# A change to a kernel

A Trainium2 kernel in raw Bass. Each change is traced through the code before it is run; then its result is given, and at the end why.

## The inputs

From the reference program:

~~~python
D_MODEL = 1024
BATCH = 1
SEQ = 512
DEPTH = 1
DEC_BATCH = 8
DEC_SEQ = 1
PAST_LEN = 4096
PAGE_SIZE = 128
HD = 64
NSA_H = D_MODEL // 128
NSA_KV = 2
NSA_R = NSA_H // NSA_KV
CMP_BLOCK = 64
N_SELECT = 16
WINDOW = 512
FOX_H = D_MODEL // 128
MEM_H = 4
N_MEM = 256
BR_W = NSA_H * HD
MEM_HD = BR_W // MEM_H
N_BRANCH = 3
ROT_DIM = HD // 4
ROPE_THETA = 500000.0
Q_BLOCK = 128
SLC_Q_BLOCK = 64
EPS = 1e-6
NEG = -1e30
BIG = 1e4
TINY = 1e-30
KV_W = NSA_KV * HD
COL_SIZES = (
    BR_W,
    2 * KV_W,
    2 * KV_W,
    2 * KV_W,
    3 * NSA_H,
    BR_W,
    BR_W,
    2 * BR_W,
    FOX_H,
    BR_W,
    BR_W,
    BR_W,
    N_BRANCH * D_MODEL,
)
N_IN = sum(COL_SIZES)
kernel_name = 'nsa_fox_memory_gated_hybrid_step'
_drawn_inputs = setup_inputs
def setup_inputs(seed: int = 0) -> dict:
    key = jax.random.key(seed)
    ks = jax.random.split(key, 24)
    f32 = jnp.float32
    n_pages = PAST_LEN // PAGE_SIZE
    n_used = DEC_BATCH * n_pages
    n_pool = n_used + max(1, n_used // 4)
    win_buf = min(WINDOW, PAST_LEN)
    def nrm(k, shape, scale=1.0):
        return scale * jax.random.normal(k, shape, f32)
    perm = jax.random.permutation(ks[8], n_pool)[:n_used]
    return {
        'x_prompt': nrm(ks[0], (BATCH, SEQ, D_MODEL)),
        'x_sample': nrm(ks[1], (DEC_BATCH, DEC_SEQ, D_MODEL)),
        'cache_nsa_cmp': nrm(ks[2], (DEPTH, n_pool, PAGE_SIZE, 2, NSA_KV, HD)),
        'cache_nsa_slc': nrm(ks[3], (DEPTH, n_pool, PAGE_SIZE, 2, NSA_KV, HD)),
        'state_nsa_win': nrm(ks[4], (DEPTH, DEC_BATCH, win_buf, 2, NSA_KV, HD)),
        'cache_fox_kv': nrm(ks[5], (DEPTH, n_pool, PAGE_SIZE, 2, FOX_H, HD)),
        'cache_fox_logf': jax.nn.log_sigmoid(3.0 + nrm(ks[6], (DEPTH, n_pool, PAGE_SIZE, FOX_H))),
        'cache_mem_kv': nrm(ks[7], (DEPTH, DEC_BATCH, N_MEM, 2, MEM_H, MEM_HD)),
        'page_table': perm.reshape(DEC_BATCH, n_pages).astype(jnp.int32),
        'mem_prompt': nrm(ks[9], (BATCH, N_MEM, D_MODEL)),
        'g_pre': 1.0 + nrm(ks[10], (DEPTH, D_MODEL), 0.1),
        'g_post': 1.0 + nrm(ks[11], (DEPTH, D_MODEL), 0.1),
        'g_mem': 1.0 + nrm(ks[12], (DEPTH, D_MODEL), 0.1),
        'w_in': nrm(ks[13], (DEPTH, D_MODEL, N_IN), D_MODEL ** -0.5),
        'b_fgate': jax.random.uniform(ks[14], (DEPTH, FOX_H), f32, 1.0, 4.0),
        'w_mem_kv': nrm(ks[15], (DEPTH, D_MODEL, 2 * BR_W), D_MODEL ** -0.5),
        'w_cmp1': nrm(ks[16], (DEPTH, 2, CMP_BLOCK, HD, HD), (CMP_BLOCK * HD) ** -0.5),
        'w_cmp2': nrm(ks[17], (DEPTH, 2, HD, HD), HD ** -0.5),
        'pe_cmp': nrm(ks[18], (DEPTH, 2, CMP_BLOCK, HD), 0.1),
        'w_branch': nrm(ks[19], (DEPTH, N_BRANCH, BR_W, D_MODEL), BR_W ** -0.5),
        'w_out': nrm(ks[20], (DEPTH, D_MODEL, D_MODEL), D_MODEL ** -0.5),
    }
def setup_inputs(seed=0):
    import zlib
    import numpy as np
    out = dict(_drawn_inputs(seed))
    spreads = {}
    factors = {}
    for name, (base, spread) in spreads.items():
        noise = np.random.default_rng([zlib.crc32(name.encode()), seed]).standard_normal(out[name].shape)
        drawn = base * np.exp(spread * noise) if base else spread * noise
        out[name] = __import__('jax').numpy.asarray(drawn.astype(out[name].dtype))
    for name, factor in factors.items():
        out[name] = (out[name] * factor).astype(out[name].dtype)
    return out
~~~

## The kernel

This version passes the check below. Parts that the changes do not touch are left out, as marked.

~~~python
from contextlib import ExitStack
import numpy as np
import concourse.bass as bass
from concourse import mybir
F32 = mybir.dt.float32
I32 = mybir.dt.int32
U32 = mybir.dt.uint32
ACT = mybir.ActivationFunctionType
ALU = mybir.AluOpType
AX = mybir.AxisListType.X
P = 128
D = 1024
DC = D // P
T = 512
NT = T // P
NB = 8
TT = T + NB
TH = TT // 2
HD = 64
H = 8
G = 2
R = H // G
# ... lines 23 to 26 left out
CB = 64
NBLK = PAGES * P // CB
# ... lines 29 to 39 left out
M_CMP, M_SLC, M_WIN, M_FK, M_FV, M_ALL = 0, 256, 512, 768, 1280, 1792
# ... lines 41 to 44 left out
AT, at = {}, 0
# ... lines 46 to 54 left out
        self.dup, self.chunks, self.last = dup, chunks, last
# ... lines 56 to 61 left out
    half = 8
# ... lines 63 to 98 left out
    for br in range(3):
# ... lines 100 to 103 left out
def compress(k):
    nc, ps, wait = k.nc, k.ps, k.wait
    UP = 2 * PAGES
    UNITS = NB * PAGES // UP
    with ExitStack() as cx:
        sb, sem = k.makers(cx)
        w1 = sb("c_w1", [P, 2, CB, P])
        page = [sb(f"c_page{i}", [P, UP + (i == 0), 256]) for i in range(2)]
        table_in, w2_in, pe_in = sem("c_table_in"), sem("c_w2_in"), sem("c_pe_in")
        w_in = [sem(f"c_w_in{v}") for v in range(2)]
# ... lines 114 to 116 left out
        pe_summed, z_done, e_done, inverted, h_done = (sem("c_" + n) for n in ("pe_summed", "z_done", "e_done", "inverted", "h_done"))
# ... lines 118 to 122 left out
        hp = [ps[i][:, 0:4 * (UP + 1 - i)].rearrange("p (v g n) -> p v g n", v=2, g=2) for i in range(2)]
        w1_d = k.w_cmp1[0]
        k.prime(*page_free, z_done, h_done, blocks_done, blocks_out)
        with nc.Block() as block:
            def load_pages(queue, i, s):
                wait(queue, page_free[s], i)
# ... lines 129 to 134 left out
            def _(sp):
# ... lines 136 to 139 left out
                for v in range(2):
                    for half in range(2):
                        rows = slice(64 * half, 64 * half + 64)
                        sp.dma_start(w1[rows, v, :, rows], w1_d[v]).then_inc(w_in[v], 16)
# ... lines 144 to 169 left out
            def _(te):
                def products(i, s):
                    wait(te, page_in[s], i * (16 * UP) + 16 * UP)
                    wait(te, z_done, i * 4 + 2 * s - 2 if s else i * 4)
                    rows = page[s][:, :, :].rearrange("p n (v g d) -> p v d g n", v=2, g=2)
                    for v in range(2):
                        if isinstance(i, int) and i == 0 and s == 0:
                            wait(te, w_in[v], 32)
# ... lines 178 to 181 left out
                def second_layer(i, s):
                    wait(te, h_done, i * 2 + s + 1)
# ... lines 184 to 203 left out
            def _(ve):
                wait(ve, page_free[0], 1)
                nc.vector.tensor_copy(k.pebias[:, :], hp[0][:, :, 0, UP]).then_inc(pe_summed, 1)
                wait(ve, pe_summed, 1)
                with ve.Fori(0, UNITS // 2) as i:
                    for s in range(2):
                        wait(ve, page_free[s], i + 1)
                        wait(ve, h_done, i * 2 + s)
                        for v in range(2):
                            nc.vector.tensor_scalar(z[:, v], hp[s][:, v, :, 0:UP], k.pebias[:, v:v + 1], None, ALU.add).then_inc(z_done, 1)
                        wait(ve, e_done, i * 4 + 2 * s + 1)
                        nc.vector.tensor_scalar_add(ez[:, :, :, :], ez[:, :, :, :], 1.0).then_inc(e_done, 1)
                        wait(ve, e_done, i * 4 + 2 * s + 2)
# ... lines 217 to 222 left out
                        last.then_inc(h_done, 1)
            @block.scalar
            def _(sc):
                def exponentials(i, s):
                    wait(sc, z_done, i * 4 + 2 * s + 2)
                    wait(sc, h_done, i * 2 + s)
                    nc.scalar.activation(ez[:, :, :, :], z[:, :, :, :], ACT.Exp, scale=-1.0).then_inc(e_done, 1)
# ... lines 230 to 246 left out
def forget(k):
    nc, ps = k.nc, k.ps
    with ExitStack() as cx:
        sb, sem = k.makers(cx)
        logf = sb("g_logf", [P, 2, P * H])
        rows = sb("g_rows", [P, 2, H, P])
# ... lines 253 to 311 left out
def norm(k):
    nc, ps = k.nc, k.ps
    with ExitStack() as cx:
        sb, sem = k.makers(cx)
# ... lines 316 to 380 left out
def project(k):
    nc, ps = k.nc, k.ps
# ... lines 383 to 420 left out
    RING, STG = 2, 3
    with ExitStack() as cx:
        sb, sem = k.makers(cx)
# ... lines 424 to 426 left out
        w_in = [sem(f"p_w_in{i}") for i in range(RING)]
# ... lines 428 to 433 left out
        def place(ch):
# ... lines 435 to 457 left out
        with nc.Block() as block:
            @block.sync
            def _(sp):
                for i, ld in enumerate(loads):
# ... lines 462 to 464 left out
                    sp.dma_start(ring[i % RING][:, :, 0:ld.w], src.rearrange("(c p) n -> p c n", p=P)).then_inc(w_in[i % RING], 16)
            @block.tensor
            def _(te):
                def product(ch):
                    te.wait_ge(w_in[ch.load % RING], 16 * (ch.load // RING + 1))
# ... lines 470 to 486 left out
                def turn(ch):
# ... lines 488 to 493 left out
                    flat = src if ch.mem else src.rearrange("p i n -> p (i n)")
                    for t in range(NM // P if ch.mem else NT):
                        last = nc.tensor.transpose(tp[:, t * P:(t + 1) * P], flat[:, t * P:(t + 1) * P], k.ident)
                    if not ch.mem:
                        last = nc.tensor.transpose(tsp[0:NB, 0:P], flat[:, T:TT], k.ident)
# ... lines 499 to 515 left out
            def _(sc):
                def copies(ch):
                    for g in range(2):
                        sc.wait_ge(dup_done, 2 * (ch.dup_no - 1) + g + 1)
                        for i in range(2):
                            last = nc.scalar.activation(halves(k.fm[:, ch.dup + g, :])[:, i, :], rp[i][:, 0:TH], ACT.Copy)
# ... lines 522 to 547 left out
            def _(ve):
# ... lines 549 to 558 left out
                def row(ch):
# ... lines 560 to 563 left out
                    else:
                        nc.vector.tensor_copy(k.row[:, :, ch.turn:ch.turn + P], tp[:, :].rearrange("p (t n) -> p t n", t=NT)).then_inc(placed, 1)
                        nc.vector.tensor_copy(k.srow[:, ch.turn:ch.turn + P], tsp[0:NB, 0:P]).then_inc(placed, 1)
                for n in range(len(chunks) + 2):
                    if 1 <= n <= len(chunks) and chunks[n - 1].rope:
# ... lines 569 to 574 stand in the diff
        sb, sem = k.makers(cx)
        e8 = sb("a_e8", [H, TT])
        m8 = sb("a_m8", [H, TT])
        bf = sb("a_bf", [H, 1])
        lrow = sb("a_lrow", [P, NT, H])
        qs = sb("a_qs", [P, 8, NB])
        gsig = sb("a_gsig", [24, TT])
# ... lines 582 to 585 left out
            sem("a_" + n) for n in ("qs_done", "q_up", "lrow_done", "lrow_out", "cum_done", "gate_row",
                                    "gate_out", "new_done", "pool_zero", "qdup_done", "last"))
        with nc.Block() as block:
            @block.sync
# ... lines 590 to 595 stand in the diff
                        (rows(k.o_mem_p), k.mrow[:, :, :]),
                        (k.o_cmp_s, k.srow[:, M_CMP:M_CMP + 256]), (k.o_slc_s, k.srow[:, M_SLC:M_SLC + 256]),
                        (k.o_win_s[:, WIN - 1, :], k.srow[:, M_WIN:M_WIN + 256]), (k.o_fkv_s, k.srow[:, M_FK:M_ALL]),
# ... lines 599 to 604 stand in the diff
                sp.wait_ge(out_done, 16 * (len(outs) + 2))
            @block.vector
            def _(ve):
                ve.wait_ge(b_in, 16)
# ... lines 609 to 619 left out
                nc.vector.tensor_scalar(qs[:, :, :], k.fm[:, K_Q:K_Q + 8, T:TT], SCALE, None, ALU.mult).then_inc(qs_done, 1)
                nc.vector.tensor_scalar(k.qf[:, :, :], k.fm[:, K_FQ:K_FQ + 4, T:TT].rearrange("p c b -> p b c"), SCALE, None, ALU.mult)
                nc.vector.tensor_scalar(k.mq[:, :, :], k.fm[:, K_MQ:K_MQ + 4, T:TT].rearrange("p c b -> p b c"), MSCALE, None, ALU.mult)
# ... lines 623 to 636 left out
                for q in range(2):
                    src = ps[5][:, q * 32:(q + 1) * 32].rearrange("p (c b) -> p b c", c=4)
                    nc.vector.tensor_copy(k.qd[:, :, :].rearrange("p b (c q) -> p q b c", q=2)[:, q], src)
                    for g in range(2):
                        rows = slice(64 * g, 64 * g + 64)
                        nc.vector.tensor_copy(k.qg[rows, :, 4 * g:4 * g + 4].rearrange("p b (c q) -> p q b c", q=2)[:, q],
                                              src[rows, :, 2 * g:2 * g + 2])
                ve.wait_ge(new_done, 1)
                ve.wait_ge(pool_zero, 2)
# ... lines 646 to 652 stand in the diff
                nc.vector.tensor_tensor(k.snew[0:NB, 0, :, :], k.snew[0:NB, 0, :, :],
                                        k.slrow[:, :].unsqueeze(1).to_broadcast([NB, NB, H]), ALU.subtract)
            @block.scalar
            def _(sc):
                sc.wait_ge(va, 3)
                nc.scalar.activation(e8[:, :], m8[:, :], ACT.Exp).then_inc(vb, 1)
                nc.scalar.activation(gsig[:, :], k.gate[:, :], ACT.Exp, scale=-1.0).then_inc(vc, 1)
                sc.wait_ge(va, 4)
# ... lines 661 to 672 stand in the diff
                nc.tensor.transpose(ps[1][0:NB, 0:H], k.logf[:, T:TT], k.ident[0:H, 0:H]).then_inc(row_done, 1)
                te.wait_ge(row_out, 1)
                for t in range(NT):
# ... lines 676 to 681 stand in the diff
                    nc.tensor.transpose(ps[3][:, t * 24:(t + 1) * 24], gsig[:, t * P:(t + 1) * P], k.ident[0:24, 0:24])
# ... lines 683 to 688 stand in the diff
                                            qs[:, 0:4, :].rearrange("p c b -> p (c b)"), start=True, stop=True)
                last.then_inc(dup_done, 1)
                for br in range(3):
# ... lines 692 to 705 stand in the diff
        hv = sb("b_hv", [P, H, 2, NT])
        kp = sb("b_kp", [P, G, 2, NT])
# ... lines 708 to 746 stand in the diff
                    last = nc.tensor.matmul(ps[1 + half][:, 0:8], k.w2d[rows, 0, :], hid[rows, 0, :], start=True, stop=True)
                last.then_inc(kp_done, 1)
                te.wait_ge(hv_done, 4)
                nc.tensor.matmul(ps[3][0:64, 0:HD], hv[:, :, :, :].rearrange("p h a t -> p (h a t)"), k.w2d[:, 1, 0:HD],
                                 start=True, stop=True).then_inc(v_done, 1)
                te.wait_ge(kp_out, 2)
                for t in range(NT):
                    for h in range(H):
                        c, rows = h // 2, slice(64 * (h % 2), 64 * (h % 2) + 64)
                        last = nc.tensor.matmul(ps[1 + h % 2][:, (t * 4 + c) * 8:(t * 4 + c + 1) * 8], k.fm[rows, K_Q + c, t * P:(t + 1) * P],
# ... lines 757 to 763 left out
                te.wait_ge(vbd_done, 1)
                for t in range(NT):
                    if t >= 2:
                        te.wait_ge(o_out, t - 1)
                    nc.tensor.matmul(ps[6 + t % 2][:, :], pt[:, t, :], vbd[:, :, :].rearrange("p h d -> p (h d)"),
                                     start=True, stop=True).then_inc(o_done, 1)
            @block.scalar
            def _(sc):
                sc.wait_ge(z_done, 2)
                nc.scalar.activation(ez[:, :, :], z[:, :, :], ACT.Exp, scale=-1.0).then_inc(e_done, 1)
                sc.wait_ge(x_step, 2)
# ... lines 775 to 781 stand in the diff
                nc.vector.tensor_scalar_add(ez[:, :, :], ez[:, :, :], 1.0).then_inc(step, 1)
                ve.wait_ge(step, 1)
                nc.vector.reciprocal(ez[:, :, :], ez[:, :, :]).then_inc(step, 1)
# ... lines 785 to 791 stand in the diff
                        src = hid[rows, 1, g * NT:(g + 1) * NT].unsqueeze(1).to_broadcast([64, R, NT])
                        nc.vector.tensor_copy(hv[rows, g * R:(g + 1) * R, half, :], src).then_inc(hv_done, 1)
                ve.wait_ge(kp_done, 1)
                for half in range(2):
                    nc.vector.tensor_copy(kp[:, :, half, :], ps[1 + half][:, 0:8].rearrange("p (g t) -> p g t", g=2)).then_inc(kp_out, 1)
                ve.wait_ge(v_done, 1)
                nc.vector.tensor_tensor(vbd[:, :, :], ps[3][0:64, 0:HD].unsqueeze(1).to_broadcast([64, H, HD]),
                                        k.headrow[0:64, :].unsqueeze(2).to_broadcast([64, H, HD]), ALU.mult).then_inc(vbd_done, 1)
# ... lines 800 to 814 left out
                nc.vector.tensor_reduce(den[:, :, :], s[:, :, :, :], AX, ALU.add).then_inc(step, 1)
                ve.wait_ge(step, 3)
                nc.vector.tensor_scalar(den[:, :, :], den[:, :, :], TINY, None, ALU.max).then_inc(step, 1)
                ve.wait_ge(step, 4)
# ... lines 819 to 822 left out
                nc.vector.tensor_copy(pt[:, :, :], ps[5][0:64, :].rearrange("p (t n) -> p t n", t=NT)).then_inc(pt_out, 1)
                for t in range(NT):
                    ve.wait_ge(o_done, t + 1)
                    gate = k.grow[:, t, 0:H].unsqueeze(2).to_broadcast([P, H, HD])
                    nc.vector.tensor_tensor(k.o[:, t, 0:BRW].rearrange("p (h d) -> p h d", h=H),
                                            ps[6 + t % 2][:, :].rearrange("p (h d) -> p h d", h=H), gate, ALU.mult).then_inc(o_out, 1)
def sample_compressed(k):
    nc, ps = k.nc, k.ps
    NG = NB * G
    with ExitStack() as cx:
        sb, sem = k.makers(cx)
        s = sb("s_s", [R, NG, NBLK])
        m, den = sb("s_m", [R, NG]), sb("s_den", [R, NG])
        pt = sb("s_pt", [64, NB, 2, R])
        flat = sb("s_flat", [1, NG * NBLK])
        imp, imp2 = sb("s_imp", [NG, NBLK]), sb("s_imp2", [NG, NBLK])
        mx = sb("s_mx", [NG, 16])
        ix = sb("s_ix", [NG, 16], U32)
        ixf = sb("s_ixf", [NG, 16])
        tab_i = sb("s_tab_i", [NG, PAGES], I32)
        tab_f = sb("s_tab_f", [NG, PAGES])
        tab = sb("s_tab", [NG, PAGES, 2])
        hot = sb("s_hot", [NG, 16, NBLK])
        first = sb("s_first", [NG, 16])
        firstT = sb("s_firstT", [16, NG])
        spread = sb("s_spread", [16, NG, 8])
        rowf = sb("s_rowf", [P, NG * 8])
        s_done, x, exp_done, imp_done, imp_out, imp_in, tab_in, t, first_turned, spread_done, rows_done, p_turned, pt_out, o_done, top = (
            sem("s_" + n) for n in ("s_done", "x", "exp_done", "imp_done", "imp_out", "imp_in", "tab_in", "t",
                                    "first_turned", "spread_done", "rows_done", "p_turned", "pt_out", "o_done", "top"))
        with nc.Block() as block:
            @block.sync
            def _(sp):
# ... lines 856 to 863 stand in the diff
                    for g in range(G):
                        n = b * G + g
                        for half in range(2):
                            rows = slice(64 * half, 64 * half + 64)
# ... lines 868 to 873 stand in the diff
                                     start=True, stop=True).then_inc(imp_done, 1)
                for b in range(NB):
                    for half in range(2):
# ... lines 877 to 882 stand in the diff
                        rows = slice(32 * g, 32 * g + 32)
                        for half in range(2):
# ... lines 885 to 892 stand in the diff
            @block.scalar
            def _(sc):
                sc.wait_ge(x, 4)
                nc.scalar.activation(s[:, :, :], s[:, :, :], ACT.Exp).then_inc(exp_done, 1)
            @block.gpsimd
            def _(pool):
                pass
            @block.vector
            def _(ve):
                wide = lambda a: a[:, :].unsqueeze(2).to_broadcast([R, NG, NBLK])
                ve.wait_ge(s_done, 1)
                for half in range(2):
                    nc.vector.tensor_copy(s[:, :, :].rearrange("p n (b a) -> p a n b", a=2)[:, half],
                                          ps[half][0:R, :].rearrange("p (n b) -> p n b", n=NG)).then_inc(x, 1)
# ... lines 907 to 917 left out
                for i in range(2):
                    nc.vector.tensor_copy(flat[0:1, 512 * i:512 * i + 512], ps[2 + i][0:1, :]).then_inc(imp_out, 1)
                ve.wait_ge(tab_in, 16 * NG)
# ... lines 921 to 924 left out
                nc.vector.tensor_tensor(tab[:, :, :], tab_f[:, :].unsqueeze(2).to_broadcast([NG, PAGES, 2]),
                                        k.blkrow[0:NG, :].rearrange("p (n a) -> p n a", a=2), ALU.add).then_inc(t, 1)
                ve.wait_ge(p_turned, 1)
                nc.vector.tensor_copy(pt[:, :, :, :], ps[4][0:64, 0:NB * 2 * R].rearrange("p (b a r) -> p b a r", b=NB, a=2)).then_inc(pt_out, 1)
                ve.wait_ge(imp_in, 16)
                nc.vector.max(out=mx[:, 0:8], in_=imp[:, :]).then_inc(top, 1)
                ve.wait_ge(top, 1)
                nc.vector.max_index(out=ix[:, 0:8], in_max=mx[:, 0:8], in_values=imp[:, :]).then_inc(top, 1)
                nc.vector.match_replace(out=imp2[:, :], in_to_replace=mx[:, 0:8], in_values=imp[:, :], imm_value=NEG).then_inc(top, 1)
# ... lines 934 to 940 left out
                nc.vector.tensor_tensor(hot[:, :, :], ixf[:, :].unsqueeze(2).to_broadcast([NG, 16, NBLK]),
                                        k.blk[0:NG, :].unsqueeze(1).to_broadcast([NG, 16, NBLK]), ALU.is_equal).then_inc(top, 1)
                ve.wait_ge(top, 7)
                ve.wait_ge(t, 3)
                nc.vector.tensor_tensor(hot[:, :, :], hot[:, :, :],
                                        tab[:, :, :].rearrange("p n a -> p (n a)").unsqueeze(1).to_broadcast([NG, 16, NBLK]), ALU.mult).then_inc(top, 1)
# ... lines 947 to 949 left out
                nc.vector.tensor_copy(firstT[:, :], ps[2][0:16, 0:NG]).then_inc(top, 1)
                ve.wait_ge(top, 9)
                nc.vector.tensor_tensor(spread[:, :, :], firstT[:, :].unsqueeze(2).to_broadcast([16, NG, 8]),
                                        k.jmask[0:16, :].unsqueeze(1).to_broadcast([16, NG, 8]), ALU.mult).then_inc(spread_done, 1)
                ve.wait_ge(rows_done, 1)
                nc.vector.tensor_scalar(rowf[:, :], ps[3][:, 0:NG * 8], k.lcol, None, ALU.add).then_inc(top, 1)
# ... lines 956 to 960 left out
def attention(k, name, pairs, units, keys, vwide, loops, addresses, mask, forget_sums, place):
    nc, ps, wait = k.nc, k.ps, k.wait
    U = len(units)
    with ExitStack() as cx:
        sb, sem = k.makers(cx)
        q, kk = ([sb(f"{name}_{n}{i}", [P, T]) for i in range(2)] for n in "qk")
        hs = [sb(f"{name}_hs{i}", [H, 2, P]) for i in range(2)]
        hsel = sb(name + "_hsel", [H, H, P])
        e = [sb(f"{name}_e{i}", [P, T]) for i in range(4)]
        pt = [sb(f"{name}_pt{i}", [P, T]) for i in range(2)]
        nm, su, rc = sb(name + "_nm", [P, U]), sb(name + "_su", [P, U]), sb(name + "_rc", [P, U])
        staged, s_done, m_done, e_done, turned, pt_out, o_done, rc_done, o_out, gr_done = (
            sem(name + "_" + n) for n in ("staged", "s_done", "m_done", "e_done", "turned", "pt_out", "o_done", "rc_done", "o_out", "gr_done"))
# ... lines 974 to 994 left out
        k.prime(e_done, turned, by=4)
        k.prime(s_done, by=U + 1)
        with nc.Block() as block:
# ... lines 998 to 1002 left out
            def _(pool):
                def body(it, idx, final):
# ... lines 1005 to 1007 left out
                    nc.gpsimd.tensor_copy(q[turn][:, :].unsqueeze(1), k.fm[:, bass.ds(qc, 1), 0:T]).then_inc(staged, 1)
# ... lines 1009 to 1016 left out
            def _(te):
                def scores(it, turn, u):
# ... lines 1019 to 1022 left out
                    wait(te, e_done, it * U + u - 3)
# ... lines 1024 to 1029 left out
                def body(it, idx, final):
                    _, _, vc, vstep = addresses(idx)
                    def values(u):
                        rows, t = units[u]
                        n = keys(t)
                        wait(te, e_done, it * U + u + 1)
# ... lines 1036 to 1064 left out
            def _(ve):
# ... lines 1066 to 1076 left out
                def body(it, idx, final):
# ... lines 1078 to 1088 left out
                    for u in range(U):
# ... lines 1090 to 1094 left out
                        wait(ve, e_done, it * U + u + 1)
# ... lines 1096 to 1103 left out
                        nc.vector.tensor_copy(pt[u % 2][:, 0:keys(t)], ps[2 + u % 2][:, 0:keys(t)]).then_inc(pt_out, 1)
# ... lines 1105 to 1114 left out
            def _(sc):
                def body(it, idx, final):
                    for u, (rows, t) in enumerate(units):
                        wait(sc, m_done, it * U + u + 1)
                        wait(sc, turned, it * U + u - 3)
                        nc.scalar.activation(e[u % 4][:, 0:keys(t)], score_bank[u % 4][:, 0:keys(t)], ACT.Exp, bias=nm[:, u:u + 1],
                                             accum_out=su[:, u:u + 1]).then_inc(e_done, 1)
                every(sc, body)
def prompt(k):
    two = [(slice(64 * j, 64 * j + 64), t) for j in range(2) for t in (0, 3, 1, 2)]
    one = [(slice(0, P), t) for t in range(NT)]
# ... lines 1126 to 1137 left out
def sample(k):
    nc, ps, wait = k.nc, k.ps, k.wait
# ... lines 1140 to 1149 left out
    with ExitStack() as cx:
        sb, sem = k.makers(cx)
# ... lines 1152 to 1186 left out
        with nc.Block() as block:
            def load_pages(queue, b, st, which, groups=range(GROUPS)):
                buf, arrive, free = ((kpage, k_in, k_free), (vpage, v_in, v_free))[which]
                for group in groups:
                    wait(queue, free[group], b * ROUNDS + st)
# ... lines 1192 to 1219 left out
            def _(te):
# ... lines 1221 to 1305 left out
                def step(b, before=2):
# ... lines 1307 to 1340 left out
            def _(ve):
# ... lines 1342 to 1425 left out
                def small_sums(b):
                    wait(ve, small_free, b + 1)
                    wait(ve, sums_turned, b)
                    nc.vector.tensor_copy(svs[:, :, :], sv_bank[0:R, 0:4 * HD].rearrange("p (i n) -> p i n", i=2)).then_inc(os_out, 1)
# ... lines 1430 to 1440 left out
                def step(b, before=2):
# ... lines 1442 to 1456 left out
def merge(k):
    nc, ps, wait = k.nc, k.ps, k.wait
    halves = lambda a: a.rearrange("p (i n) -> p i n", i=2)
    banks = lambda i: [ps[2 * i], ps[2 * i + 1]]
    with ExitStack() as cx:
        sb, sem = k.makers(cx)
        br = sb("e_br", [P, 12, TT])
# ... lines 1464 to 1469 left out
        with ExitStack() as ix:
            sb1, _ = k.makers(ix)
            RING = 2
# ... lines 1473 to 1476 left out
            w_in = [sem(f"e_w_in{i}") for i in range(RING)]
            proj_done, e_done, step, gs_done, turned, br_out, so_done, sn_done = (
                sem("e_" + n) for n in ("proj_done", "e_done", "step", "gs_done", "turned", "br_out", "so_done", "sn_done"))
            cols = [C_NSILU, C_FSILU, C_MSILU]
            with nc.Block() as block:
                @block.sync
                def _(sp):
                    for i in range(N // 2):
# ... lines 1485 to 1487 left out
                        sp.dma_start(ring[i % RING][:, :, :], k.w_in[:, col:col + 2 * P].rearrange("(c p) n -> p c n", p=P)).then_inc(w_in[i % RING], 16)
# ... lines 1489 to 1495 left out
                def _(te):
                    nc.tensor.matmul(ps[7][:, 0:2 * NB * H], k.dupall, k.ow[:, :, :, :].rearrange("p i b h -> p (i b h)"), start=True, stop=True)
                    nc.tensor.matmul(ps[7][:, 2 * NB * H:3 * NB * H], k.dupall[0:64, :], k.oc[:, :, :].rearrange("p b h -> p (b h)"), start=True, stop=True).then_inc(so_done, 1)
                    for n in range(N):
                        te.wait_ge(w_in[(n // 2) % RING], 16 * (n // (2 * RING) + 1))
# ... lines 1501 to 1513 left out
                def _(sc):
                    for n in range(N):
# ... lines 1516 to 1520 left out
                        last.then_inc(e_done, 1)
# ... lines 1522 to 1525 left out
                def _(ve):
# ... lines 1527 to 1538 left out
                    for n in range(N):
                        ve.wait_ge(e_done, n + 1)
                        en = e[n % 2]
                        nc.vector.tensor_scalar_add(en[:, :, :], en[:, :, :], 1.0).then_inc(step, 1)
                        ve.wait_ge(step, 2 * n + 1)
                        nc.vector.reciprocal(en[:, :, :], en[:, :, :]).then_inc(step, 1)
                        ve.wait_ge(step, 2 * n + 2)
# ... lines 1546 to 1552 left out
                        flat = gs[:, :, :].rearrange("p i n -> p (i n)")
                        own = (sn[:, 0], k.of[:, :, :], k.om[:, :, :])[n // 4][:, n % 4, :]
                        nc.vector.tensor_tensor(br[:, n, T:TT], flat[:, T:TT], own, ALU.mult)
                        nc.vector.tensor_tensor(br[:, n, 0:T], flat[:, 0:T], ps[4 + n % 2][:, :], ALU.mult).then_inc(br_out, 1)
        with ExitStack() as ix:
# ... lines 1558 to 1562 left out
            w_in = [sem(f"e_m_in{i}") for i in range(3)]
            z_done = [sem(f"e_z_done{i}") for i in range(3)]
            g_done, e_done, step, part, mt_done = (sem("e_m_" + n) for n in ("g_done", "e_done", "step", "part", "mt_done"))
            acc = sb1("e_acc", [P, 2, TH])
            k.prime(*z_done, part)
            with nc.Block() as block:
                @block.sync
                def _(sp):
                    with sp.Fori(0, DC) as d:
                        for b in range(3):
                            wait(sp, z_done[b], d)
                            sp.dma_start(wg[b][:, :, :], k.w_in[:, bass.ds(d * P + (C_BGATE + b * D), P)].rearrange("(c p) n -> p c n", p=P)).then_inc(w_in[b], 16)
                            sp.dma_start(wb[b][:, :, :], k.w_branch[b][:, bass.ds(d * P, P)].rearrange("(c p) n -> p c n", p=P)).then_inc(w_in[b], 16)
                @block.tensor
                def _(te):
                    with te.Fori(0, DC) as d:
                        for b in range(3):
                            wait(te, w_in[b], d * 32 + 32)
# ... lines 1581 to 1589 left out
                            last.then_inc(z_done[b], 1)
                @block.scalar
                def _(sc):
                    with sc.Fori(0, DC) as d:
                        for b in range(3):
# ... lines 1595 to 1599 left out
                            last.then_inc(e_done, 1)
                @block.vector
                def _(ve):
                    with ve.Fori(0, DC) as d:
                        for b in range(3):
                            zb = ps[2:4] if b % 2 == 0 else ps[6:8]
                            wait(ve, e_done, d * 3 + b + 1)
                            nc.vector.tensor_scalar_add(e[b % 2][:, :, :], e[b % 2][:, :, :], 1.0).then_inc(step, 1)
                            wait(ve, step, d * 6 + 2 * b + 1)
                            nc.vector.reciprocal(e[b % 2][:, :, :], e[b % 2][:, :, :]).then_inc(step, 1)
                            wait(ve, step, d * 6 + 2 * b + 2)
                            wait(ve, z_done[b], d + 1)
# ... lines 1612 to 1677 left out
def hybrid_step(nc, x_prompt, x_sample, cache_nsa_cmp, cache_nsa_slc, state_nsa_win, cache_fox_kv, cache_fox_logf,
                cache_mem_kv, page_table, mem_prompt, g_pre, g_post, g_mem, w_in, b_fgate, w_mem_kv, w_cmp1, w_cmp2,
# ... lines 1680 to 1690 left out
    k.w_in, k.b_fgate, k.w_mem, k.w_cmp1, k.w_cmp2, k.pe_cmp = w_in[0], b_fgate, w_mem_kv[0], w_cmp1, w_cmp2, pe_cmp
# ... lines 1692 to 1696 left out
    def makers(cx):
        held, sems = cx.enter_context(ExitStack()), []
        def semaphore(name):
            sems.append(held.enter_context(nc.semaphore(name)))
            return sems[-1]
        def clear():
            if sems:
                for s in sems:
                    primed.pop(s.num, None)
                with nc.Block() as block:
                    @block.gpsimd
                    def _(pool):
                        for s in sems:
                            pool.sem_clear(s)
        cx.callback(clear)
        return (lambda name, shape, dt=F32: cx.enter_context(nc.sbuf_tensor(name, shape, dt))), semaphore
# ... lines 1713 to 1721 left out
    k.prime, k.wait = prime, wait
    with ExitStack() as cx:
        k.makers = makers
        sb, sem = makers(cx)
        k.logf_in, k.slc_in = [sem(f"logf_in{i}") for i in range(2)], sem("slc_in")
        k.ps = [cx.enter_context(nc.psum_tensor(f"bank{i}", [P, 512], F32)) for i in range(8)]
# ... lines 1728 to 1738 left out
        k.xnT = sb("xnT", [P, DC, TT])
# ... lines 1740 to 1747 left out
        with ExitStack() as px:
            sb1, _ = makers(px)
            k.mnT = sb1("mnT", [P, DC, NM])
            norm(k)
            k.fm = sb1("fm", [P, K_ALL, TT])
            k.row = sb1("row", [P, NT, M_ALL])
            k.mrow, k.mkT = sb1("mrow", [P, NM // P, 2 * BRW]), sb1("mkT", [P, MH, NM])
            k.ncum, k.grow = sb1("ncum", [H, T]), sb1("grow", [P, NT, 24])
            with ExitStack() as gx:
# ... lines 1757 to 1765 stand in the diff
_INS = ['x_prompt', 'x_sample', 'cache_nsa_cmp', 'cache_nsa_slc', 'state_nsa_win', 'cache_fox_kv', 'cache_fox_logf',
        'cache_mem_kv', 'page_table', 'mem_prompt', 'g_pre', 'g_post', 'g_mem', 'w_in', 'b_fgate', 'w_mem_kv', 'w_cmp1',
        'w_cmp2', 'pe_cmp', 'w_branch', 'w_out']
_OUTS = [((1, T, D), (T, D)), ((NB, 1, D), (NB, D)), ((1, 1, T, 2, G, HD), (T, 256)), ((1, 1, T, 2, G, HD), (T, 256)),
         ((1, 1, WIN, 2, G, HD), (T, 256)), ((1, 1, T, 2, H, HD), (T, 2 * BRW)), ((1, 1, T, H), (T, H)),
         ((1, 1, NM, 2, MH, P), (NM, 2 * BRW)), ((1, NB, 1, 2, G, HD), (NB, 256)), ((1, NB, 1, 2, G, HD), (NB, 256)),
         ((1, NB, WIN, 2, G, HD), (NB, WIN, 256)), ((1, NB, 1, 2, H, HD), (NB, 2 * BRW)), ((1, NB, 1, H), (NB, H))]
# ... lines 1773 to 1784 left out
~~~

## The check

Each version is built for the chip and then run in the instruction-level simulator with its race detector on. The run must end, and the outputs must be finite and agree with the reference within bounds. A version can fail by a data race, a semaphore race, a deadlock, NaN or inf, wrong values, a read of memory that it has not written, or a refusal by the build. The simulator fills memory that was never written with NaN and refuses most reads of bytes that still belong to an earlier tile. The race detector takes semaphore waits and drains, with what follows from them, as order. Queue order serves between TensorE's matmuls and transposes, except in the row-tile case below; on another engine it does not order a compute instruction's write after an earlier compute instruction's read, whatever the distance. It also counts as data races, when nothing orders them, two engines on one PSUM bank and 32-partition quadrant, reads included; two matmuls from different row tiles of one tiling mode into one bank and quadrant; and two Pool instructions in which different Q7 cores both read or both write the same 16 partitions, the cores being counted from each operand's start partition. A wait on an engine's compute instruction covers its earlier compute instructions. Most reads of SBUF or PSUM bytes last written under another tensor's name are refused, padding included.

## Change 1, to the kernel above

~~~diff
--- before.py
+++ after.py
@@ -569,6 +569,27 @@
                         rope(chunks[n - 1])
                     if n >= 2 and chunks[n - 2].turn is not None:
                         row(chunks[n - 2])
+W1_CHUNK = 16
+W1_CHUNKS = 2 * HD // W1_CHUNK
+HID_BANK = slice(256, 272)
+def load_hidden(k, queue, n):
+    v, d = n * W1_CHUNK // HD, n * W1_CHUNK % HD
+    if n == 0:
+        queue.wait_ge(k.w1_zero, 4)
+    if n >= 2:
+        queue.wait_ge(k.hidden_done, n - 1)
+    for half in range(2):
+        rows = slice(64 * half, 64 * half + 64)
+        queue.dma_start(k.w1[n % 2][rows, :, rows], k.w_cmp1[0, v][:, d:d + W1_CHUNK, :]).then_inc(k.w1_in[n % 2], 16)
+def hidden_products(k, te, n):
+    v, d = n * W1_CHUNK // HD, n * W1_CHUNK % HD
+    out = k.ps[7][:, HID_BANK].rearrange("p (v n) -> p v n", v=2)[:, v]
+    rows = k.row[:, :, M_CMP + 128 * v:M_CMP + 128 * v + 128].rearrange("p t (g d) -> p d g t", g=2)
+    te.wait_ge(k.w1_in[n % 2], 32 * (n // 2 + 1))
+    for i in range(W1_CHUNK):
+        last = k.nc.tensor.matmul(out, k.w1[n % 2][:, i, :], rows[:, d + i], start=d + i == 0, stop=d + i == HD - 1,
+                                  skip_group_check=True)
+    last.then_inc(k.hidden_done, 1)
 def gates(k):
     nc, ps = k.nc, k.ps
     with ExitStack() as cx:
@@ -590,6 +611,8 @@
             def _(sp):
                 sp.dma_start(bf[:, :], k.b_fgate.rearrange("a h -> h a")).then_inc(b_in, 16)
                 sp.dma_start(gsel[:, :], k.selectors[:, 0:12 * P]).then_inc(gsel_in, 16)
+                for n in range(2):
+                    load_hidden(k, sp, n)
                 rows = lambda a: a.rearrange("(t p) n -> p t n", p=P)
                 outs = [(rows(k.o_cmp_p), k.row[:, :, M_CMP:M_CMP + 256]), (rows(k.o_slc_p), k.row[:, :, M_SLC:M_SLC + 256]),
                         (rows(k.o_win_p), k.row[:, :, M_WIN:M_WIN + 256]), (rows(k.o_fkv_p), k.row[:, :, M_FK:M_ALL]),
@@ -599,6 +622,8 @@
                         (k.o_win_s[:, 0:WIN - 1, :], k.state_win[:, 1:WIN, :])]
                 for dst, src in outs:
                     sp.dma_start(dst, src).then_inc(out_done, 16)
+                load_hidden(k, sp, 2)
+                load_hidden(k, sp, 3)
                 sp.wait_ge(row_out, 2)
                 sp.dma_start(rows(k.o_logf_p), lrow[:, :, :]).then_inc(out_done, 16)
                 sp.dma_start(k.o_logf_s, k.slrow[:, :]).then_inc(out_done, 16)
@@ -646,7 +671,7 @@
                 diag = k.diag[0:NB, :].unsqueeze(1).to_broadcast([NB, 4, NB])
                 for br in range(3):
                     for j in range(2):
-                        sc = ps[6 + j][0:NB, br * 32:(br + 1) * 32].rearrange("p (c b) -> p c b", c=4)
+                        sc = (ps[6], ps[0])[j][0:NB, br * 32:(br + 1) * 32].rearrange("p (c b) -> p c b", c=4)
                         nc.vector.tensor_tensor(k.snew[0:NB, br, :, :].rearrange("p b (c j) -> p j c b", j=2)[:, j], sc, diag, ALU.add).then_inc(scl, 1)
                 ve.wait_ge(scl, 6)
                 ve.wait_ge(row_out, 2)
@@ -661,12 +686,18 @@
                 nc.scalar.activation(e8[:, :], e8[:, :], ACT.Ln).then_inc(vb, 1)
             @block.gpsimd
             def _(pool):
+                for i in range(2):
+                    nc.gpsimd.memset(k.w1[i][0:64, :, 64:128], 0.0).then_inc(k.w1_zero, 1)
+                    nc.gpsimd.memset(k.w1[i][64:128, :, 0:64], 0.0).then_inc(k.w1_zero, 1)
+                pool.wait_ge(k.w1_zero, 4)
                 nc.gpsimd.memset(k.qg[:, :, :], 0.0).then_inc(pool_zero, 1)
                 nc.gpsimd.memset(k.snew[:, :, :, :], NEG).then_inc(pool_zero, 1)
                 nc.gpsimd.tensor_scalar(k.fm[:, K_Q:K_MQ, 0:T], k.fm[:, K_Q:K_MQ, 0:T], SCALE, None, ALU.mult)
                 nc.gpsimd.tensor_scalar(k.fm[:, K_MQ:K_FK, 0:T], k.fm[:, K_MQ:K_FK, 0:T], MSCALE, None, ALU.mult)
             @block.tensor
             def _(te):
+                te.wait_ge(k.w1_zero, 4)
+                hidden_products(k, te, 0)
                 te.wait_ge(va, 6)
                 for t in range(NT):
                     nc.tensor.transpose(ps[0][:, t * H:(t + 1) * H], k.logf[:, t * P:(t + 1) * P], k.ident[0:H, 0:H])
@@ -676,6 +707,7 @@
                     last = nc.tensor.matmul(ps[2][0:H, t * P:T], lrow[:, t, :], k.cum[:, 0:T - t * P],
                                             start=t == 0, stop=t == NT - 1, skip_group_check=True)
                 last.then_inc(cum_done, 1)
+                hidden_products(k, te, 1)
                 te.wait_ge(gate_row, 2)
                 te.wait_ge(gsel_in, 16)
                 for t in range(NT):
@@ -683,6 +715,7 @@
                 for n in range(12):
                     last = nc.tensor.matmul(ps[4][:, n * NB:(n + 1) * NB], gsel[:, n * P:(n + 1) * P], gsig[:, T:TT], start=True, stop=True)
                 last.then_inc(gate_out, 1)
+                hidden_products(k, te, 2)
                 te.wait_ge(qs_done, 1)
                 for q in range(2):
                     last = nc.tensor.matmul(ps[5][:, q * 32:(q + 1) * 32], k.dup[:, q * P:(q + 1) * P],
@@ -692,14 +725,14 @@
                     for h in range(H):
                         c, rows = h // 2, slice(64 * (h % 2), 64 * (h % 2) + 64)
                         place = K_FK + c if br == 0 else K_KD + 2 * (br - 1) + h // R
-                        last = nc.tensor.matmul(ps[6 + h % 2][0:NB, (br * 4 + c) * NB:(br * 4 + c + 1) * NB], k.fm[rows, place, T:TT],
+                        last = nc.tensor.matmul((ps[6], ps[0])[h % 2][0:NB, (br * 4 + c) * NB:(br * 4 + c + 1) * NB], k.fm[rows, place, T:TT],
                                                 qs[rows, (4 if br == 0 else 0) + c, :], start=True, stop=True)
                 last.then_inc(new_done, 1)
+                hidden_products(k, te, 3)
 def prompt_compressed(k):
     nc, ps = k.nc, k.ps
     with ExitStack() as cx:
         sb, sem = k.makers(cx)
-        w1 = sb("b_w1", [P, CB, P])
         z = sb("b_z", [P, 2, 8])
         ez = sb("b_ez", [P, 2, 8])
         hid = sb("b_hid", [P, 2, 8])
@@ -708,39 +741,23 @@
         vbd = sb("b_vbd", [64, H, HD])
         s = sb("b_s", [P, NT, H, 8])
         m, den = sb("b_m", [P, NT, H]), sb("b_den", [P, NT, H])
-        pt = w1[0:64, 0:NT, :]
-        w_in, zeroed, hid_done, z_done, e_done, h_done, step, hv_done, kp_done, kp_out, v_done, vbd_done = (
-            sem("b_" + n) for n in ("w_in", "zeroed", "hid_done", "z_done", "e_done", "h_done", "step", "hv_done",
+        pt = sb("b_pt", [64, NT, P])
+        zeroed, z_done, e_done, h_done, step, hv_done, kp_done, kp_out, v_done, vbd_done = (
+            sem("b_" + n) for n in ("zeroed", "z_done", "e_done", "h_done", "step", "hv_done",
                                     "kp_done", "kp_out", "v_done", "vbd_done"))
         q_done, s_done, x_step, exp_done, turned, pt_out, o_done, o_out = (
             sem("b_" + n) for n in ("q_done", "s_done", "x_step", "exp_done", "turned", "pt_out", "o_done", "o_out"))
         masked = sem("b_masked")
-        hp = ps[0][:, 0:16].rearrange("p (v n) -> p v n", v=2)
+        hp = ps[7][:, HID_BANK].rearrange("p (v n) -> p v n", v=2)
         with nc.Block() as block:
             @block.sync
             def _(sp):
-                sp.wait_ge(zeroed, 1)
-                for v in range(2):
-                    if v:
-                        sp.wait_ge(hid_done, 1)
-                    for half in range(2):
-                        rows = slice(64 * half, 64 * half + 64)
-                        sp.dma_start(w1[rows, :, rows], k.w_cmp1[0, v]).then_inc(w_in, 16)
+                pass
             @block.gpsimd
             def _(pool):
-                nc.gpsimd.memset(w1[0:64, :, 64:128], 0.0)
-                nc.gpsimd.memset(w1[64:128, :, 0:64], 0.0).then_inc(zeroed, 1)
-                pool.wait_ge(zeroed, 1)
                 nc.gpsimd.memset(hv[:, :, :, :], 0.0).then_inc(zeroed, 1)
             @block.tensor
             def _(te):
-                te.wait_ge(zeroed, 1)
-                for v in range(2):
-                    te.wait_ge(w_in, 32 * (v + 1))
-                    rows = k.row[:, :, M_CMP + 128 * v:M_CMP + 128 * v + 128].rearrange("p t (g d) -> p d g t", g=2)
-                    for d in range(HD):
-                        last = nc.tensor.matmul(hp[:, v], w1[:, d, :], rows[:, d], start=d == 0, stop=d == HD - 1)
-                    last.then_inc(hid_done, 1)
                 te.wait_ge(h_done, 1)
                 for half in range(2):
                     rows = slice(64 * half, 64 * half + 64)
@@ -775,7 +792,6 @@
                 nc.scalar.activation(s[:, :, :, :], s[:, :, :, :], ACT.Exp).then_inc(exp_done, 1)
             @block.vector
             def _(ve):
-                ve.wait_ge(hid_done, 2)
                 for v in range(2):
                     nc.vector.tensor_scalar(z[:, v], hp[:, v], k.pebias[:, v:v + 1], None, ALU.add).then_inc(z_done, 1)
                 ve.wait_ge(e_done, 1)
@@ -785,7 +801,7 @@
                 ve.wait_ge(step, 2)
                 nc.vector.tensor_tensor(hid[:, :, :], z[:, :, :], ez[:, :, :], ALU.mult).then_inc(h_done, 1)
                 ve.wait_ge(h_done, 1)
-                ve.wait_ge(zeroed, 2)
+                ve.wait_ge(zeroed, 1)
                 for half in range(2):
                     rows = slice(64 * half, 64 * half + 64)
                     for g in range(G):
@@ -856,8 +872,11 @@
                 for g in range(G):
                     for b in range(NB):
                         sp.dma_start(tab_i[b * G + g:b * G + g + 1, :], k.page_table[b:b + 1, :]).then_inc(tab_in, 16)
-                sp.wait_ge(imp_out, 2)
-                sp.dma_start(imp[:, :], flat[0:1, :].rearrange("o (n b) -> o n b", n=NG)).then_inc(imp_in, 16)
+                for n in range(W1_CHUNKS // 2, W1_CHUNKS):
+                    load_hidden(k, sp, n)
+                    if n == W1_CHUNKS // 2 + 1:
+                        sp.wait_ge(imp_out, 2)
+                        sp.dma_start(imp[:, :], flat[0:1, :].rearrange("o (n b) -> o n b", n=NG)).then_inc(imp_in, 16)
             @block.tensor
             def _(te):
                 for b in range(NB):
@@ -868,6 +887,7 @@
                             last = nc.tensor.matmul(ps[half][0:R, n * PAGES:(n + 1) * PAGES], k.qd[rows, b, g * R:(g + 1) * R],
                                                     k.kcb[rows, b, g * PAGES:(g + 1) * PAGES], start=True, stop=True)
                 last.then_inc(s_done, 1)
+                hidden_products(k, te, 4)
                 te.wait_ge(x, 7)
                 for i in range(2):
                     nc.tensor.matmul(ps[2 + i][0:1, :], k.ones[0:R, 0:1], s[:, 8 * i:8 * i + 8, :].rearrange("p n b -> p (n b)"),
@@ -877,6 +897,7 @@
                         src = s[:, 2 * b:2 * b + 2, :].rearrange("p g (n a) -> p a (g n)", a=2)[:, half]
                         last = nc.tensor.transpose(ps[4][0:64, (b * 2 + half) * R:(b * 2 + half + 1) * R], src, k.ident[0:R, 0:R])
                 last.then_inc(p_turned, 1)
+                hidden_products(k, te, 5)
                 te.wait_ge(pt_out, 1)
                 for b in range(NB):
                     for g in range(G):
@@ -885,8 +906,10 @@
                             last = nc.tensor.matmul(ps[5 + g][0:64, b * R:(b + 1) * R], k.vcb[rows, b, 64 * half:64 * half + 64],
                                                     pt[rows, b, half, :], start=half == 0, stop=half == 1, skip_group_check=True)
                 last.then_inc(o_done, 1)
+                hidden_products(k, te, 6)
                 te.wait_ge(t, 4)
                 nc.tensor.transpose(ps[2][0:16, 0:NG], first[:, :], k.ident[0:NG, 0:NG]).then_inc(first_turned, 1)
+                hidden_products(k, te, 7)
                 te.wait_ge(spread_done, 1)
                 nc.tensor.matmul(ps[3][:, 0:NG * 8], k.epart[0:16, :], spread[:, :, :].rearrange("p n j -> p (n j)"),
                                  start=True, stop=True).then_inc(rows_done, 1)
@@ -1757,9 +1780,14 @@
                 sb2, _ = makers(gx)
                 k.gate, k.logf = sb2("gate", [24, TT]), sb2("logf", [H, TT])
                 project(k)
-                gates(k)
+                with ExitStack() as hx:
+                    sb3, sem3 = makers(hx)
+                    k.w1 = [sb3(f"h_w1{i}", [P, W1_CHUNK, P]) for i in range(2)]
+                    k.w1_in = [sem3(f"h_w1_in{i}") for i in range(2)]
+                    k.w1_zero, k.hidden_done = sem3("h_w1_zero"), sem3("h_hidden_done")
+                    gates(k)
+                    sample_compressed(k)
             prompt_compressed(k)
-            sample_compressed(k)
             prompt(k)
         sample(k)
         merge(k)
~~~

### Trace

1. The diff in order.
- New constants: `W1_CHUNK = 16`, `W1_CHUNKS` = 128/16 = 8, `HID_BANK` = columns 256 to 271. New helpers `load_hidden` and `hidden_products` use `k.w1[0..1]`, `k.w1_in[0..1]`, `k.w1_zero`, `k.hidden_done`, bank 7.
- `gates` sync: loads 0 and 1 early, 2 and 3 after the outputs.
- `gates` vector and tensor: the odd-head scores move from bank 7 to bank 0.
- `gates` pool: four memsets on `k.w1`, then a wait.
- `gates` tensor: products 0 to 3.
- `prompt_compressed`: `b_w1`, its loads, its products and two memsets go; `b_pt` is new; `hp` moves to bank 7; the `zeroed` count drops from 2 to 1.
- `sample_compressed`: loads 4 to 7 around the `imp` DMA, products 4 to 7.
- Driver: scope `hx` holds `k.w1` and four semaphores; `sample_compressed` now precedes `prompt_compressed`.

2. Indices. n=0: v=0, d=0. n=3: v=0, d=48. n=4: v=1, d=0. n=7: v=1, d=48. The source `k.w_cmp1[0, v][:, d:d + W1_CHUNK, :]` is [64, 16, 64], and the destination `k.w1[n % 2][rows, :, rows]` is [64, 16, 64]. `k.w1[..][:, i, :]` holds feature d+i and meets `rows[:, d + i]`, which is [128, 2, 4], with an output of 8 columns. The old loop paired `w1[:, d, :]` with `rows[:, d]`, so the same 64 terms are summed for each v.

3. Accumulation flags. `start` is true only at n=0, i=0 and n=4, i=0; `stop` at n=3, i=15 and n=7, i=15. The Trainium skill's PSUM page says that a starting matmul clears the bits of the whole bank in the written quadrants. Does anything clear bank 7 while v=0 is open? In `gates` the old bank 7 user was `ps[6 + h % 2]`, now `(ps[6], ps[0])[h % 2]`. The remaining tensor outputs shown are banks 0 to 5 and that pair. The v=1 start at n=4 comes after v=0 has had all 64 terms, and only bits are cleared, so columns 256 to 263 keep their data. In `sample_compressed` the outputs are `ps[half]`, `ps[2 + i]`, `ps[4]`, `ps[5 + g]`, `ps[2]` and `ps[3]`; none is bank 7.

4. Does bank 0 still hold something when the odd-head scores land? Earlier it takes the `k.logf` transposes at columns 0 to 31, which the vector engine copies into `lrow`. The copy itself is among the left-out lines, but tensor runs `te.wait_ge(row_out, 1)` before it uses `lrow[:, t, :]`, so the wait must cover that copy if the passing sums are right. The new scores come much later on the same queue. Row tiles: odd heads use K rows 64 to 127 and all go to bank 0; even heads use 0 to 63 and all go to bank 6. The earlier transposes are separated from them by that same vector round trip. The vector read uses `(ps[6], ps[0])[j]`, with j matching h % 2, after `new_done`. Product 3 then writes bank 7 while vector may read banks 6 and 0: no shared bank.

5. Zero blocks. The memsets fill rows 0:64, columns 64:128 and rows 64:128, columns 0:64 of both buffers; the DMAs write the two diagonal blocks. Every byte of [128, 16, 128] is written under its own name before use, and later loads touch only the diagonals. Sync has `wait_ge(k.w1_zero, 4)` at n=0 and tensor has the same wait.

6. Pool cores. Counted from the start partition, cores 0 to 3 write partitions 0 to 63 in one memset and 64 to 127 in the next, so no two different cores share a 16-partition group among the four. The full-height `qg` memset would put core 4 on partitions 64 to 79, which core 0 wrote. Is that ordered? `pool.wait_ge(k.w1_zero, 4)` stands between them, as the GPSIMD page asks.

7. Buffer reuse. Load n waits `hidden_done` >= n-1, which is the completion of product n-2, the last user of that buffer. Load 2 waits 1, load 4 waits 3, load 7 waits 6. Tensor waits `w1_in` >= 32, 32, 64, 64, 96, 96, 128, 128 for n=0 to 7. Each load adds 2 x 16, and the next load on a semaphore is issued only after the product that waited on the previous one, so no foreign increments can fill a count. The DMA page's warning about two DMAs sharing a semaphore concerns partial sums; here each wait needs both halves in full.

8. Progress in `gates`. Sync: loads 0 and 1 need pool only. `gsel` and `bf` are issued first. Load 2 needs product 0, which is first on tensor. Load 3 needs product 1, which follows the cumulative sums; these need `va` and `row_out` from vector, fed by `b_in`, already issued. Product 2 needs load 2, product 3 needs load 3. The DMAs after load 3 feed only `out_done`, and its total is unchanged. No cycle.

9. Progress in `sample_compressed`. Loads 4 and 5 need counts 3 and 4, already reached since `hidden_done` stands at 4. Product 4 waits 96 on buffer 0, issued. Then tensor waits `x` and issues `imp_done` work; vector raises `imp_out` to 2 before waiting `p_turned`. Product 5 needs load 5, which precedes `sp.wait_ge(imp_out, 2)`. Load 6 needs `imp_out` 2 and count 5; load 7 needs count 6, from product 5. Product 6 precedes the wait on `t` and needs only load 6. Product 7 needs load 7. Vector's `first_turned` and `rows_done` follow. No engine waits on something behind its own wait.

10. Semaphore life. `sem3` clears run when `hx` closes, after both functions. The new waits are plain `wait_ge` on absolute values, so no priming is involved. `gates` clearing its own semaphores leaves `hidden_done` at 4.

11. `prompt_compressed` reads `hp` with no wait. Who orders it after product 7? Product 7 precedes the matmul carrying `rows_done` on tensor, and vector waits `rows_done` in the previous block; a wait on an engine's compute instruction covers its earlier compute instructions. That closes it even apart from the block end. Bank 7 is overwritten by `ps[6 + t % 2]` at t=1, after `vbd_done` and the vector chain that follows the read of `hp`. `zeroed` now gets one increment, from `hv`, and vector waits 1; tensor's old wait on it is gone together with its memsets.

12. `b_pt` is [64, 4, 128]. Vector copies all of `ps[5][0:64, :]` into it, and tensor reads `pt[:, t, :]` on partitions 0 to 63 against `vbd` on the same rows. Fully written first.

13. Space. Old `prompt_compressed`: 32768 + 192 + 256 + 64 + 2048 + 1024 + 256 = 36608 bytes. New `sample_compressed` scope: about 15040, plus 16384 for `k.w1`, plus 4160 for `gate` and `logf` = 35584. `gates`: about 12772 + 16384 + 4160 = 33316. Both stay below the former use at the same base.

14. Reordering. `sample_compressed` reads `k.qd`, `k.kcb`, `k.vcb` and `k.page_table`, from `gates` or earlier; nothing printed in `prompt_compressed` writes them. `k.row`, read by the products, is written in `project` and only read afterwards. Its left-out tail lines ran before `prompt` already and still do.

15. Weighing. No fault has been met. The riskiest new access is the sum in bank 7 held open across other matmuls; it closes through `(ps[6], ps[0])[h % 2]`, which clears bank 7 of other starts. Next is the unwaited read of `hp`, closed by vector's `rows_done` wait. The forecast is that the version passes.

Verdict before the run: it passes the check (chance of passing: 90 in 100).

### Result

The version passed the check.

## Why change 1 passed

A near version failed with a data race:

~~~text
RaceCondition: Serialization hazard (Pool instruction with Q7 core 0 writing SBUF partitions 64-79 then Pool instruction with Q7 core 4 writing SBUF partitions 64-79): the earlier instruction is Pool instruction #29 and engine Pool is only synchronized with Pool instructions through #25 when the current instruction issues; two Q7 cores both reading, or both writing, the same 16 SBUF partitions at the same time can corrupt data and hang the Pool engine (seen on trn2 hardware). Make the Pool engine wait for the earlier instruction's completion before it issues the current one.
Earlier instruction:
[cut]
~~~

From that version to this one:

~~~diff
--- before.py
+++ after.py
@@ -672,5 +672,5 @@
                 for br in range(3):
                     for j in range(2):
-                        sc = ps[6 + j][0:NB, br * 32:(br + 1) * 32].rearrange("p (c b) -> p c b", c=4)
+                        sc = (ps[6], ps[0])[j][0:NB, br * 32:(br + 1) * 32].rearrange("p (c b) -> p c b", c=4)
                         nc.vector.tensor_tensor(k.snew[0:NB, br, :, :].rearrange("p b (c j) -> p j c b", j=2)[:, j], sc, diag, ALU.add).then_inc(scl, 1)
                 ve.wait_ge(scl, 6)
@@ -690,4 +690,5 @@
                     nc.gpsimd.memset(k.w1[i][0:64, :, 64:128], 0.0).then_inc(k.w1_zero, 1)
                     nc.gpsimd.memset(k.w1[i][64:128, :, 0:64], 0.0).then_inc(k.w1_zero, 1)
+                pool.wait_ge(k.w1_zero, 4)
                 nc.gpsimd.memset(k.qg[:, :, :], 0.0).then_inc(pool_zero, 1)
                 nc.gpsimd.memset(k.snew[:, :, :, :], NEG).then_inc(pool_zero, 1)
@@ -725,5 +726,5 @@
                         c, rows = h // 2, slice(64 * (h % 2), 64 * (h % 2) + 64)
                         place = K_FK + c if br == 0 else K_KD + 2 * (br - 1) + h // R
-                        last = nc.tensor.matmul(ps[6 + h % 2][0:NB, (br * 4 + c) * NB:(br * 4 + c + 1) * NB], k.fm[rows, place, T:TT],
+                        last = nc.tensor.matmul((ps[6], ps[0])[h % 2][0:NB, (br * 4 + c) * NB:(br * 4 + c + 1) * NB], k.fm[rows, place, T:TT],
                                                 qs[rows, (4 if br == 0 else 0) + c, :], start=True, stop=True)
                 last.then_inc(new_done, 1)
~~~

The easiest place to break was the Pool queue in `gates`. The memset of `k.w1[i][64:128, :, 0:64]` starts at partition 64, so its core 0 writes partitions 64 to 79. The memset of `k.qg[:, :, :]` starts at partition 0, so its core 4 writes that same group. `pool.wait_ge(k.w1_zero, 4)` now stands between them. It is passed only when all four memsets have completed.

The near version lacked that line, and its message names exactly core 0, then core 4, on 64-79. The pair is likely one of the two upper memsets and the `qg` memset, since the instructions are not printed. The deciding rule, cores counted from the operand's start, comes from the check and the message.

The other differing lines move the odd-head scores from bank 7 to bank 0. Left in bank 7, their `start=True` on `[0:NB]` would clear the bits of quadrant 0 between products 2 and 3. By the PSUM page, product 3 would then overwrite the partial sum there. Vector's read of bank 7 could also meet product 3's writes. Neither effect was reached by the near run (not run). `(ps[6], ps[0])[h % 2]` removes both.

On a chip. No chip run of this version is shown, and a pass in the simulator leaves that open.

The trace in hindsight. The forecast was right. Step 6 decided the Pool question with the same cores and partitions as the near message, and steps 3 and 4 closed bank 7. One attribution in step 6 is false: "as the GPSIMD page asks". That page asks for a wait before an instruction that reads partitions another core wrote; here both instructions write, and the rule is the check's. The byte sums in step 13 recount to 36608, 35584 and 33316. Step 4 inferred the copy into `lrow` behind `row_out` from left-out lines, and step 8 likewise took the link from `b_in` to `va` from lines partly left out; step 13 took the size of `gsel` from an unprinted line. The pass settles those doubts for the simulator.

To carry over. When half-height Pool memsets are added before a full-height one, count the Q7 cores from each start partition and look for a Pool wait between them. When an accumulation stays open across other matmuls, check every `start=True` in its bank and quadrants.
